# A change to a kernel

A Trainium2 kernel in Tile for eight cores. Each change is traced through the code before it is run; then its result is given, and at the end why.

## The inputs

From the reference program:

~~~python
D_MODEL = 1024
BATCH = 1
SEQ = 1024
DEPTH = 1
D_SSM = 1024
D_ATTN = 1024
D_MIX = D_SSM + D_ATTN
SSM_HEAD_DIM = 64
SSM_HEADS = D_SSM // SSM_HEAD_DIM
SSM_GROUPS = 2
SSM_HPG = SSM_HEADS // SSM_GROUPS
D_STATE = 128
D_CONV = 5
CHUNK = 128
CONV_CH = D_SSM + 2 * SSM_GROUPS * D_STATE
ATTN_HEAD_DIM = 64
ATTN_HEADS = D_ATTN // ATTN_HEAD_DIM
KV_HEADS = 4
Q_PER_KV = ATTN_HEADS // KV_HEADS
WINDOW = 128
BLK = 128
NUM_BUCKETS = 32
MAX_DISTANCE = 128
MAX_EXACT = 8
EPS = 1e-6
NEG_INF = -1e30
PROJ_SIZES = [
    D_SSM,
    CONV_CH,
    2 * SSM_HEADS,
    ATTN_HEADS * ATTN_HEAD_DIM,
    KV_HEADS * ATTN_HEAD_DIM,
    KV_HEADS * ATTN_HEAD_DIM,
    D_ATTN,
]
D_PROJ = int(sum(PROJ_SIZES))
PROJ_SPLITS = [int(s) for s in np.cumsum(PROJ_SIZES)[:-1]]
kernel_name = "hymba_ssd_swa_bidir_layer"
_drawn_inputs = setup_float32
def setup_float32(seed: int = 0) -> dict:
    key = jax.random.key(0)
    ks = jax.random.split(key, 16)
    f32 = jnp.float32
    x = jax.random.normal(ks[0], (BATCH, SEQ, D_MODEL), f32)
    norm_in_g = 1.0 + 0.02 * jax.random.normal(ks[1], (D_MODEL,), f32)
    w_in = jax.random.normal(ks[2], (D_MODEL, D_PROJ), f32) * D_MODEL ** -0.5
    conv_w = jax.random.normal(ks[3], (D_CONV, CONV_CH), f32) * D_CONV ** -0.5
    conv_b = 0.02 * jax.random.normal(ks[4], (CONV_CH,), f32)
    dt0 = jnp.exp(jax.random.uniform(ks[5], (2, SSM_HEADS), f32,
                                     math.log(1e-3), math.log(1e-1)))
    dt_bias = dt0 + jnp.log(-jnp.expm1(-dt0))
    a_log = jnp.log(jax.random.uniform(ks[6], (2, SSM_HEADS), f32, 1.0, 16.0))
    d_skip = 1.0 + 0.1 * jax.random.normal(ks[7], (SSM_HEADS,), f32)
    ssd_norm_g = 1.0 + 0.02 * jax.random.normal(ks[8], (D_SSM,), f32)
    rel_bias = 0.1 * jax.random.normal(ks[9], (NUM_BUCKETS, ATTN_HEADS), f32)
    sink = 0.5 * jax.random.normal(ks[10], (ATTN_HEADS,), f32)
    attn_norm_g = 1.0 + 0.02 * jax.random.normal(ks[11], (D_ATTN,), f32)
    w_out = jax.random.normal(ks[12], (DEPTH, D_MIX, D_MODEL), f32) * D_MIX ** -0.5
    final_norm_g = 1.0 + 0.02 * jax.random.normal(ks[13], (D_MODEL,), f32)
    return {"x": x, "norm_in_g": norm_in_g, "w_in": w_in, "conv_w": conv_w,
            "conv_b": conv_b, "dt_bias": dt_bias, "a_log": a_log, "d_skip": d_skip,
            "ssd_norm_g": ssd_norm_g, "rel_bias": rel_bias, "sink": sink,
            "attn_norm_g": attn_norm_g, "w_out": w_out, "final_norm_g": final_norm_g}
def setup_float32(seed=0):
    import zlib
    import numpy as np
    out = dict(_drawn_inputs(seed))
    spreads = {}
    factors = {'conv_b': 3.514,
     'ssd_norm_g': 6.181,
     'sink': 8.0,
     'attn_norm_g': 5.653,
     'final_norm_g': 2.738}
    for name, (base, spread) in spreads.items():
        noise = np.random.default_rng([zlib.crc32(name.encode()), seed]).standard_normal(out[name].shape)
        drawn = base * np.exp(spread * noise) if base else spread * noise
        out[name] = __import__('jax').numpy.asarray(drawn.astype(out[name].dtype))
    for name, factor in factors.items():
        out[name] = (out[name] * factor).astype(out[name].dtype)
    return out
def setup_inputs():
    return {k: jnp.asarray(v).astype(jnp.bfloat16) for k, v in setup_float32(0).items()}
~~~

## The kernel

This version passes the check below. Parts that the changes do not touch are left out, as marked.

~~~python
import math
import numpy as np
import ml_dtypes
from concourse import mybir
import concourse.bass as bass
from concourse.replica_groups import get_cc_xor_peer_info
BF = mybir.dt.bfloat16
F32 = mybir.dt.float32
ACT = mybir.ActivationFunctionType
ALU = mybir.AluOpType
AX = mybir.AxisListType
ET = mybir.EngineType
GROUPS = [list(range(8))]
EPS = 1e-6
_dbg = None
def dump(name, ap):
    if _dbg is not None:
        _dbg(name, ap)
def input_shard_spec():
    return {"x": (None, ("core_a", "core_b", "hbm"), None)}
def _consts():
    t = np.arange(128)
# ... lines 23 to 42 left out
def kernel(tc, ins, outs):
    nc = tc.nc
    out = outs[0]
    V, S, P, T = nc.vector, nc.scalar, nc.gpsimd, nc.tensor
    cst_d = nc.inline_tensor(_consts(), name="cst_tab")
    vd = nc.dram_tensor("vd_scratch", [16, 512], BF)
# ... lines 49 to 51 left out
    def peer(logical, node, x):
        q = get_cc_xor_peer_info(logical, x, node_id_4=node)
        return dict(pid=q.peer_pid, routing_id=q.peer_routing_id, dma_engine_mask=q.peer_dma_mask)
    def ndma(logical, node, x):
        return bin(peer(logical, node, x)["dma_engine_mask"]).count("1")
    def ring_send(cc, recv, to_next, to_prev):
        for arm in tc.SwitchCoreId([ET.Pool], n=256):
            r = arm.logical % 8
            if r < 7:
                cc.remote_dma(to_next[0], to_next[1], remote_sem=recv, **peer(arm.logical, arm.node_id_4, r ^ (r + 1)))
            if r > 0:
                cc.remote_dma(to_prev[0], to_prev[1], remote_sem=recv, **peer(arm.logical, arm.node_id_4, r ^ (r - 1)))
    def ring_wait(cc, recv, acquire):
        for arm in tc.SwitchCoreId([ET.Pool], n=256):
            r = arm.logical % 8
            n = 0
            for o in (r - 1, r + 1):
                if 0 <= o < 8:
                    n += ndma(arm.logical ^ r ^ o, arm.node_id_4, r ^ o)
            cc.wait_inc(recv, n, acquire=acquire)
    with tc.sbuf_pool(name="sb", bufs=1) as sb, tc.psum_pool(name="ps", bufs=1) as ps, \
            tc.manual_schedule(engines={ET.PE, ET.DVE, ET.Activation, ET.Pool, ET.SP}):
        SHARE = {"every": "dg", "Wo0": "Wbc", "Wo1": "Wxs0", "Wo2": "Wxs1", "Wo3": "Wq0", "Sf": "af", "Sb": "ab",
                 "snd2": "Wkv", "yd": "E", "oat": "xhn",
                 "zs": "gin", "mine": "xn1", "res": "Wz0", "fin": "Wz1", "car": "Wkv", "carb": "xhn2", "gfin": "xs", "gas": "xn1", "th0": "xpre", "th1": "Wq1"}
        def st(shape, dt, name):
            return sb.tile(shape, dt, name=name, tag=SHARE.get(name, name))
        def pa(name, shape=(128, 512), dt=F32):
            return ps.tile(list(shape), dt, name=name, tag="A", bufs=6)
        def pt(name, shape=(128, 1024), dt=BF):
            return ps.tile(list(shape), dt, name=name, tag="T", bufs=2)
        def evac(out_ap, in_ap, eng):
            if eng == "V":
                V.tensor_copy(out=out_ap, in_=in_ap)
            else:
                S.activation(out_ap, in_ap, ACT.Copy)
        def after(inst, dep, why):
            tc.add_manual_dep(inst.ins, dep.ins.name,
                              mybir.DependencyInfo(mybir.DependencyClass.Sync, mybir.DependencyReason.DATA), reason=why)
        chain = []
        def big(eng, **kw):
            d = eng.dma_start(**kw)
            if len(chain) >= 4:
                after(d, chain[-4], "load window")
            chain.append(d)
            return d
        def wload(name, c0, n):
            t = st([128, 8, n], BF, name)
            for hh in range(4):
                big(nc.sync, out=t[:, hh * 2:(hh + 1) * 2, :],
                    in_=w_in[hh * 256:(hh + 1) * 256, c0:c0 + n].rearrange("(k p) c -> p k c", p=128))
            return t
        cst = st([128, 768], BF, "cst")
        oht = st([33, 512], BF, "oht")
        rb = st([33, 16], BF, "rb")
        cwr = st([6, 1536], BF, "cwr")
        cbr = st([1, 1024], BF, "cbr")
        gro = st([1, 1024], BF, "gro")
        gsm = st([16, 128], BF, "gsm")
        small = st([128, 96], BF, "small")
        cst32 = st([128, 4], F32, "cst32")
        P.memset(cst32[:, 0:1], EPS)
        P.memset(cst32[:, 1:2], 1.0)
        P.memset(cst32[:, 2:3], 4.0 * EPS)
        P.memset(cst32[:, 3:4], -0.5)
        NHALF = cst32[:, 3:4]
        P.memset(rb[:], 1.0)
        one_r = st([1, 128], BF, "one_r")
        P.memset(one_r[:], 1.0)
        EPSC = cst32[:, 0:1]
        ONE32 = cst32[:, 1:2]
        xh = st([4, 1024], BF, "xh")
        V.memset(xh[:], 0.0)
        knb = st([128, 2, 512], BF, "knb")
        V.memset(knb[:], 0.0)
        X1 = st([128, 1024], BF, "x1")
        nc.sync.dma_start(out=X1[:], in_=x[0, :, :])
        nc.scalar.dma_start(out=gro[:], in_=ins["norm_in_g"][:].unsqueeze(0))
        nc.sync.dma_start(out=cst[:], in_=cst_d[:, 0:768])
        S.preload_act_table_set("natural_log_exp_and_others")
        nc.scalar.dma_start(out=cwr[0:5, :], in_=ins["conv_w"][:, :])
        nc.scalar.dma_start(out=cwr[5:6, :], in_=ins["conv_b"][:].unsqueeze(0))
        I = cst[:, 0:128]
        ULE = cst[:, 128:256]
        UGE = cst[:, 256:384]
        SGT = cst[:, 384:512]
        SLT = cst[:, 512:640]
        ONES = cst[:, 640:768]
        Wkv = wload("Wkv", 3616, 512)
        Wbc = wload("Wbc", 2048, 544)
        nc.sync.dma_start(out=oht[:], in_=cst_d[0:33, 768:1280])
        nc.sync.dma_start(out=rb[0:32, :], in_=ins["rel_bias"][:, :])
        nc.sync.dma_start(out=small[:, 32:64], in_=ins["a_log"][:, :].flatten().partition_broadcast(128))
        nc.sync.dma_start(out=small[:, 0:32], in_=ins["dt_bias"][:, :].flatten().partition_broadcast(128))
        nc.sync.dma_start(out=cbr[:], in_=ins["conv_b"][0:1024].unsqueeze(0))
        Wxs = [wload("Wxs0", 1024, 512)]
        nc.sync.dma_start(out=small[:, 64:80], in_=ins["d_skip"][:].partition_broadcast(128))
        nc.sync.dma_start(out=small[:, 80:96], in_=ins["sink"][:].partition_broadcast(128))
        nc.sync.dma_start(out=gsm[0:8, :], in_=ins["ssd_norm_g"][:].rearrange("(k p) -> k p", p=128))
        nc.sync.dma_start(out=gsm[8:16, :], in_=ins["attn_norm_g"][:].rearrange("(k p) -> k p", p=128))
        Wxs.append(wload("Wxs1", 1536, 512))
        Wq = [wload("Wq0", 2592, 512)]
        biasT = st([128, 16, 384], BF, "biasT")
        kpad = st([128, 3, 4, 128], BF, "kpad")
        negA = st([128, 32], F32, "negA")
        def rstd_of(dst, ss, n):
            S.activation(dst, ss, ACT.Ln, scale=1.0 / n, bias=EPSC)
            S.activation(dst, dst, ACT.Exp, scale=-0.5)
        junk = st([128, 1024], BF, "junk")
        def normed(src, n, tag):
            ss = st([n, 1], F32, "ss" + tag)
            rs = st([n, 1], F32, "rs" + tag)
            S.activation(junk[0:n, :], src[:], ACT.Square, accum_out=ss[:])
            S.activation(rs[:], ss[:], ACT.Ln, scale=1.0 / 1024, bias=EPSC[0:n])
            S.activation(rs[:], rs[:], ACT.Exp, scale=-0.5)
            return rs
        gin = st([128, 1024], BF, "gin")
        gbs = []
        for i in range(2):
            gb = pa("gb")
            T.matmul(gb[:], one_r[:], gro[:, i * 512:(i + 1) * 512], start=True, stop=True)
            gbs.append(gb)
        for i in range(2):
            evac(gin[:, i * 512:(i + 1) * 512], gbs[i][:], "V")
        rs1 = normed(X1, 128, "1")
        xn1 = st([128, 1024], BF, "xn1")
        V.tensor_tensor(out=xn1[:], in0=X1[:], in1=gin[:], op=ALU.mult)
        cps = pa("cps", (128, 72))
        for t in range(12):
            T.matmul(cps[:, t * 6:(t + 1) * 6], cwr[:, t * 128:(t + 1) * 128], cst[0:6, 0:6], start=True, stop=True)
        cw = st([128, 12, 6], F32, "cw")
        V.tensor_copy(out=cw[:].rearrange("p a b -> p (a b)"), in_=cps[:])
        V.tensor_scalar(out=xn1[:], in0=xn1[:], scalar1=rs1[:], scalar2=None, op0=ALU.mult)
        warm = pa("warm")
        for i in range(3):
            T.matmul(warm[:], I, cst[:, 0:512], start=True, stop=True)
        dg = st([128, 12, 5, 128], BF, "dg")
        def diag(t, eng):
            if eng == "P":
                P.tensor_tensor(out=dg[:, t, :, :], in0=I.unsqueeze(1).to_broadcast([128, 5, 128]),
                                in1=cw[:, t, 0:5].unsqueeze(2).to_broadcast([128, 5, 128]), op=ALU.mult)
                return
            for k in range(5):
                if eng == "V":
                    V.tensor_scalar(out=dg[:, t, k, :], in0=I, scalar1=cw[:, t, k:k + 1], scalar2=None, op0=ALU.mult)
                else:
                    S.activation(dg[:, t, k, :], I, ACT.Copy, scale=cw[:, t, k:k + 1])
        OWN = slice(2, 130)
        HAL = slice(0, 132)
        edge = st([128, 2], F32, "edge")
        for arm in tc.SwitchCoreId([ET.Pool], n=256):
            r = arm.logical % 8
            P.memset(edge[:, 0:1], 1e30 if r == 0 else 0.0)
            P.memset(edge[:, 1:2], 1e30 if r == 7 else 0.0)
        hT = st([128, 8, 132], BF, "hT")
        rcv = st([128, 8, 264], BF, "rcv")
        cm = tc.collective(replica_groups=GROUPS, shared_outs=[xh[:], knb[:], rcv[:]], sems=3)
        cc = cm.__enter__()
        xrecv, krecv, recv = cc.sems
        ring_send(cc, xrecv, (xh[0:2, :], X1[126:128, :]), (xh[2:4, :], X1[0:2, :]))
        ring_wait(cc, xrecv, [xh[:]])
        for t in (10, 11):
            diag(t, "P")
        tp1 = pt("tpx1")
        for k in range(8):
            T.transpose(tp1[:, k * 128:(k + 1) * 128], xn1[:, k * 128:(k + 1) * 128], I)
        tpv = tp1[:].rearrange("p (k s) -> p k s", k=8)
        xhn = st([4, 1024], BF, "xhn")
        rsh = normed(xh, 4, "h")
        evac(hT[:, 0:4, 2:130], tpv[:, 0:4, :], "V")
        evac(hT[:, 4:8, 2:130], tpv[:, 4:8, :], "S")
        V.tensor_tensor(out=xhn[:], in0=xh[:], in1=gin[0:4, :], op=ALU.mult)
        V.tensor_scalar(out=xhn[:], in0=xhn[:], scalar1=rsh[:], scalar2=None, op0=ALU.mult)
        kvs = st([128, 512], BF, "kvs")
        kp = pa("kp", (128, 256))
        for hf in range(2):
            for k in range(8):
                T.matmul(kp[:, hf * 128:(hf + 1) * 128], Wkv[:, k, hf * 128:(hf + 1) * 128], hT[:, k, OWN], start=(k == 0), stop=(k == 7))
        evac(kvs[:, 0:256], kp[:], "S")
        vp = pa("vp", (128, 256))
        for k in range(8):
            T.matmul(vp[:], hT[:, k, OWN], Wkv[:, k, 256:512], start=(k == 0), stop=(k == 7))
        evac(kvs[:, 256:512], vp[:], "S")
        for t in (0, 1, 2, 3):
            diag(t, "P")
        ring_send(cc, krecv, (knb[:, 0, :], kvs[:]), (knb[:, 1, :], kvs[:]))
        P.memset(kpad[:], 0.0)
        S.activation(negA[:], small[:, 32:64], ACT.Exp)
        tph = pt("tph", (128, 32))
        for k in range(8):
            T.transpose(tph[:, k * 4:(k + 1) * 4], xhn[:, k * 128:(k + 1) * 128], I[0:4, 0:4])
        tphv = tph[:].rearrange("p (k s) -> p k s", k=8)
        evac(hT[:, :, 0:2], tphv[:, :, 0:2], "V")
        evac(hT[:, :, 130:132], tphv[:, :, 2:4], "V")
        vps = pa("vps", (16, 512))
        T.matmul(vps[:], rb[:], oht[:], start=True, stop=True)
        vsb = st([16, 512], BF, "vsb")
        dps = pa("dps", (128, 32))
        for k in range(8):
            T.matmul(dps[:], hT[:, k, OWN], Wbc[:, k, 512:544], start=(k == 0), stop=(k == 7))
        u = st([128, 32], F32, "u")
        V.tensor_tensor(out=u[:], in0=dps[:], in1=small[:, 0:32], op=ALU.add)
        nu = st([128, 32], F32, "nu")
        V.scalar_tensor_tensor(out=nu[:], in0=u[:], scalar=-1.0, in1=u[:], op0=ALU.mult, op1=ALU.min)
        eu = st([128, 32], F32, "eu")
        S.activation(eu[:], nu[:], ACT.Exp)
        lu = st([128, 32], F32, "lu")
        S.activation(lu[:], eu[:], ACT.Ln, bias=ONE32)
        diag(4, "S")
        diag(8, "V")
        dt = st([128, 32], F32, "dt")
        V.scalar_tensor_tensor(out=dt[:], in0=u[:], scalar=0.0, in1=lu[:], op0=ALU.max, op1=ALU.add)
        a = st([128, 32], BF, "a")
        V.scalar_tensor_tensor(out=a[:], in0=dt[:], scalar=-1.0, in1=negA[:], op0=ALU.mult, op1=ALU.mult)
        V.tensor_scalar(out=vsb[:], in0=vps[:], scalar1=-1.0, scalar2=None, op0=ALU.mult)
        xpre = st([128, 12, 132], BF, "xpre")
        def proj_pre(tiles, wt, c0, eng):
            pp = pa("pp_pre", (128, 3 * 132))
            n = len(tiles)
            for i, t in enumerate(tiles):
                for k in range(8):
                    T.matmul(pp[:, i * 132:(i + 1) * 132], wt[:, k, c0 + i * 128:c0 + (i + 1) * 128], hT[:, k, HAL],
                             start=(k == 0), stop=(k == 7))
            evac(xpre[:, tiles[0]:tiles[0] + n, :].rearrange("p a b -> p (a b)"), pp[:, 0:n * 132], eng)
        bc = st([128, 4, 128], BF, "bc")
        def conv_bc(i):
            pc = pa("pc", (128, 128))
            for k in range(5):
                T.matmul(pc[:], dg[:, 8 + i, k, :], xpre[:, 8 + i, k:k + 128], start=(k == 0), stop=(k == 4))
            S.activation(bc[:, i, :], pc[:], ACT.Silu, bias=cw[:, 8 + i, 5:6])
        xs = st([128, 1024], BF, "xs")
        def conv_xs(hf):
            pc = pa("pcx")
            T.matmul(pc[:], ONES[0:1, :], cbr[:, hf * 512:(hf + 1) * 512], start=True, stop=False)
            for t in range(4):
                for k in range(5):
                    T.matmul(pc[:, t * 128:(t + 1) * 128], xpre[:, hf * 4 + t, k:k + 128], dg[:, hf * 4 + t, k, :],
                             start=False, stop=(k == 4 and t == 3))
            S.activation(xs[:, hf * 512:(hf + 1) * 512], pc[:], ACT.Silu)
        proj_pre([8, 9], Wbc, 0, "V")
        diag(9, "V")
        proj_pre([10, 11], Wbc, 256, "V")
        cps2 = pa("cps2", (128, 96))
        T.matmul(cps2[:, 0:16], ULE, a[:, 0:16], start=True, stop=True)
        T.matmul(cps2[:, 16:32], UGE, a[:, 16:32], start=True, stop=True)
        T.matmul(cps2[:, 32:64], ONES, a[:], start=True, stop=True)
        T.matmul(cps2[:, 64:80], SGT, a[:, 0:16], start=True, stop=True)
        T.matmul(cps2[:, 80:96], SLT, a[:, 16:32], start=True, stop=True)
        ecs = st([128, 96], F32, "ecs")
        S.activation(ecs[:], cps2[:], ACT.Exp)
        S.preload_act_table_set("silu_and_others")
        af = st([128, 16, 128], BF, "af")
        ab = st([128, 16, 128], BF, "ab")
        def bc128(o, c, m, q, eng):
            hs = slice(q * 8, (q + 1) * 8)
            eng.tensor_tensor(out=o[:, hs, :], in0=a[:, c + q * 8:c + (q + 1) * 8].unsqueeze(2).to_broadcast([128, 8, 128]),
                              in1=m.unsqueeze(1).to_broadcast([128, 8, 128]), op=ALU.mult)
        wd = st([128, 32], F32, "wd")
        bc128(ab, 16, UGE, 0, V)
        V.tensor_tensor(out=wd[:], in0=dt[:], in1=ecs[:, 64:96], op=ALU.mult)
# ... lines 312 to 316 left out
        P.tensor_copy(out=shi, in_=cdv)
        P.tensor_tensor(out=slo, in0=cdv, in1=shi, op=ALU.subtract)
        for t in (5, 6, 7):
            diag(t, "P")
        bc128(af, 0, ULE, 1, P)
        for i in range(4):
            conv_bc(i)
        proj_pre([0, 1, 2], Wxs[0], 0, "V")
        proj_pre([3], Wxs[0], 384, "S")
        proj_pre([4, 5, 6], Wxs[1], 0, "V")
        proj_pre([7], Wxs[1], 384, "S")
        cbp = pa("cbp", (128, 256))
        for g in range(2):
            T.matmul(cbp[:, g * 128:(g + 1) * 128], bc[:, g, :], bc[:, 2 + g, :], start=True, stop=True)
        gps = pa("gps", (128, 16))
        T.matmul(gps[:], gsm[:], cst[0:16, 0:16], start=True, stop=True)
        gcol = st([128, 16], F32, "gcol")
        tpb = pt("tpb", (128, 256))
        for g in range(2):
            T.transpose(tpb[:, g * 128:(g + 1) * 128], bc[:, g, :], I)
        Bsn = st([128, 2, 128], BF, "Bsn")
        V.tensor_copy(out=Bsn[:].rearrange("p a b -> p (a b)"), in_=tpb[:])
        cbf = st([128, 2, 128], BF, "cbf")
        cbb = st([128, 2, 128], BF, "cbb")
        cbv = cbp[:].rearrange("p (g l) -> p g l", g=2)
        V.tensor_tensor(out=cbf[:], in0=cbv, in1=ULE.unsqueeze(1).to_broadcast([128, 2, 128]), op=ALU.mult)
        V.tensor_tensor(out=cbb[:], in0=cbv, in1=UGE.unsqueeze(1).to_broadcast([128, 2, 128]), op=ALU.mult)
        V.tensor_copy(out=gcol[:], in_=gps[:])
# ... lines 345 to 357 left out
        Xbd = st([128, 16, 64], BF, "Xbd")
        def xmul(o, w, c, g, eng):
            hs = slice(g * 8, (g + 1) * 8)
            eng.tensor_tensor(out=o[:, hs, :], in0=xs3[:, hs, :],
                              in1=w[:, c + g * 8:c + (g + 1) * 8].unsqueeze(2).to_broadcast([128, 8, 64]), op=ALU.mult)
        def state(g):
            for di, Xd in ((0, Xfd), (1, Xbd)):
                sp = pa("sp")
                T.matmul(sp[:], Bsn[:, g, :], Xd[:, g * 8:(g + 1) * 8, :].rearrange("p a b -> p (a b)"), start=True, stop=True)
                evac(snd[:, g * 4:(g + 1) * 4, di * 128:(di + 1) * 128], sp[:].rearrange("p (d f) -> p d f", d=4), "VS"[di])
# ... lines 368 to 370 left out
        zs = st([128, 1024], BF, "zs")
        gas = st([128, 1024], BF, "gas")
# ... lines 373 to 376 left out
        QP = {}
        def qproj(hf):
            QP[hf] = qp = pa("qp")
            for j in range(4):
                for k in range(8):
                    T.matmul(qp[:, j * 128:(j + 1) * 128], Wq[hf][:, k, j * 128:(j + 1) * 128], hT[:, k, OWN], start=(k == 0), stop=(k == 7))
        def q_evac(hf):
            qv = QP[hf][:].rearrange("p (a m s) -> p a m s", a=2, m=2)
            for e in range(2):
                for aa in range(2):
                    o_ = qT[aa * 64:(aa + 1) * 64, hf * 4 + e * 2:hf * 4 + e * 2 + 2, :]
                    i_ = qv[e * 64:(e + 1) * 64, aa]
                    if hf == 0:
                        V.tensor_scalar(out=o_, in0=i_, scalar1=-0.125, scalar2=None, op0=ALU.mult)
                    else:
                        S.activation(o_, i_, ACT.Copy, scale=-0.125)
        qproj(0)
        xmul(Xf, dt, 0, 0, P)
        xmul(Xb, dt, 16, 0, P)
        xmul(xsD, small, 64, 0, P)
        state(1)
        q_evac(0)
        inc = cc.remote_dma_broadcast_einops(rcv[:], snd[:], remote_sem=recv, rearrange="R p S f -> S p R f")
        ring_wait(cc, krecv, [knb[:]])
        cc.wait_inc(recv, inc, acquire=[rcv[:]])
        cm.__exit__(None, None, None)
        rdec = st([128, 8, 4], F32, "rdec")
        P.tensor_tensor(out=rdec[:, :, 0:2], in0=rcv[:, :, 256:258], in1=rcv[:, :, 260:262], op=ALU.add)
        P.tensor_tensor(out=rdec[:, ::-1, 2:4], in0=rcv[:, :, 258:260], in1=rcv[:, :, 262:264], op=ALU.add)
        S.preload_act_table_set("exp_and_others")
        E = st([128, 16, 128], BF, "E")
        def e_block(q):
            gp = pa("gp")
            T.matmul(gp[:], SGT, af[:, q * 4:(q + 1) * 4, :].rearrange("p a b -> p (a b)"), start=True, stop=False)
            T.matmul(gp[:], SLT, ab[:, q * 4:(q + 1) * 4, :].rearrange("p a b -> p (a b)"), start=False, stop=True)
            S.activation(E[:, q * 4:(q + 1) * 4, :].rearrange("p a b -> p (a b)"), gp[:], ACT.Exp)
        Sf = st([128, 16, 128], BF, "Sf")
        Sb = st([128, 16, 128], BF, "Sb")
        def s_mul(g):
            hs = slice(g * 8, (g + 1) * 8)
            V.tensor_tensor(out=Sf[:, hs, :], in0=E[:, hs, :], in1=cbf[:, g, :].unsqueeze(1).to_broadcast([128, 8, 128]), op=ALU.mult)
            V.tensor_tensor(out=Sb[:, hs, :], in0=E[:, hs, :], in1=cbb[:, g, :].unsqueeze(1).to_broadcast([128, 8, 128]), op=ALU.mult)
        snd2 = st([128, 8, 256], BF, "snd2")
        V.memset(snd2[:, 0, 0:128], 0.0)
        V.memset(snd2[:, 7, 128:256], 0.0)
        ctmp = st([128, 128], F32, "ctmp")
        def scan_f():
            for c in range(7):
                inc_ = rcv[:, c, 0:128]
                nxt = snd2[:, c + 1, 0:128]
                if c == 0:
                    P.tensor_copy(out=nxt, in_=inc_)
                    continue
                P.tensor_tensor(out=ctmp[:].rearrange("p (h d) -> p h d", h=2), in0=snd2[:, c, 0:128].rearrange("p (h d) -> p h d", h=2),
                                in1=rdec[:, c, 0:2].unsqueeze(2).to_broadcast([128, 2, 64]), op=ALU.mult)
                P.tensor_tensor(out=nxt, in0=ctmp[:], in1=inc_, op=ALU.add)
        def scan_b(lo, hi):
            for c in range(lo, hi):
                inc_ = rcv[:, 7 - c, 128:256]
                if c == 0:
                    V.tensor_copy(out=snd2[:, 6, 128:256], in_=inc_)
                    continue
                for h in range(2):
                    hs = slice(128 + h * 64, 192 + h * 64)
                    V.scalar_tensor_tensor(out=snd2[:, 6 - c, hs], in0=snd2[:, 7 - c, hs], scalar=rdec[:, c, 2 + h:3 + h],
                                           in1=rcv[:, 7 - c, hs], op0=ALU.mult, op1=ALU.add)
        for b, src in ((1, kvs[:, 0:256]), (0, knb[:, 0, 0:256]), (2, knb[:, 1, 0:256])):
            sv = src.rearrange("p (h s) -> p h s", h=2)
            V.tensor_copy(out=kpad[0:64, b, 0::2, :], in_=sv[0:64])
            V.tensor_copy(out=kpad[64:128, b, 1::2, :], in_=sv[64:128])
        vvb = [knb[:, 0, 256:512], kvs[:, 256:512], knb[:, 1, 256:512]]
        yd = st([128, 1024], F32, "yd")
        yps, yos = {}, {}
# ... lines 450 to 452 left out
        def y_diag(g):
            yps[g] = yp = pa("yp")
            T.matmul(yp[:], I, xsD[:, g * 8:(g + 1) * 8, :].rearrange("p a b -> p (a b)"), start=True, stop=False)
            for h in range(8):
                T.matmul(yp[:, h * 64:(h + 1) * 64], Sf[:, g * 8 + h, :], Xf[:, g * 8 + h, :], start=False, stop=False)
                T.matmul(yp[:, h * 64:(h + 1) * 64], Sb[:, g * 8 + h, :], Xb[:, g * 8 + h, :], start=False, stop=False)
        rcv2 = st([128, 8, 256], BF, "rcv2")
        r2v = rcv2[:].rearrange("p c (d f) -> p c d f", d=2)
        def a2a2():
            with tc.collective(replica_groups=GROUPS, shared_outs=[rcv2[:]], sems=1) as cc:
                (recv,) = cc.sems
                inc = cc.remote_dma_broadcast_einops(rcv2[:], snd2[:], remote_sem=recv, rearrange="R p S f -> S p R f")
                xmul(Xf, dt, 0, 1, P)
                xmul(Xb, dt, 16, 1, P)
                xmul(xsD, small, 64, 1, P)
                cc.wait_inc(recv, inc, acquire=[rcv2[:]])
        scan_f()
        every32 = st([128, 4096], F32, "every")
        qproj(1)
        q_evac(1)
        Wo = []
        for i in range(4):
            t = st([128, 4, 1024], BF, f"Wo{i}")
            r0 = i * 512
            for hh in range(4):
                big(nc.sync, out=t[:, hh:hh + 1, :], in_=w_out[0, r0 + hh * 128:r0 + (hh + 1) * 128, :].rearrange("(k p) c -> p k c", p=128))
            Wo.append(t)
        gfin = st([128, 1024], BF, "gfin")
        nc.sync.dma_start(out=gfin[:], in_=ins["final_norm_g"][:].partition_broadcast(128))
        nsk = st([128, 16], F32, "nsk")
        V.tensor_scalar(out=nsk[:], in0=small[:, 80:96], scalar1=-1.0, scalar2=None, op0=ALU.mult)
# ... lines 484 to 491 left out
        SP, LG, PB, PT_, OP = {}, {}, {}, {}, {}
        def hid(i):
            hf, j, aa = heads[i]
            return hf * 8 + aa * 4 + j
        def a_scores(i):
            hf, j, aa = heads[i]
            h = hid(i)
            SP[i] = pa("sps", (128, 384))
            T.matmul(SP[i][:].rearrange("p (b s) -> p b s", b=3), qT[:, hf * 4 + (j % 2) * 2 + j // 2, :], kpad[:, :, hf * 2 + aa, :],
                     start=True, stop=True)
            LG[i] = sb.tile([128, 384], F32, name="lg", tag="lg", bufs=3)
            V.tensor_tensor_reduce(out=LG[i][:], in0=SP[i][:], in1=biasT[:, h, ::-1], scale=1.0, scalar=nsk[:, h:h + 1],
                                   op0=ALU.add, op1=ALU.min, accum_out=nm[:, h:h + 1])
        rd = st([128, 16], F32, "rd")
        ES = {}
        def a_exp(i):
            h = hid(i)
            PB[i] = sb.tile([128, 384], BF, name="pb", tag="pb", bufs=4)
            S.activation(PB[i][:], LG[i][:], ACT.Exp, bias=nm[:, h:h + 1], scale=-1.0, accum_out=den[:, h:h + 1])
            if i % 8 == 7:
                hs = slice(hid(i) // 8 * 8, hid(i) // 8 * 8 + 8)
                es = st([128, 8], F32, f"es{i // 8}")
                V.tensor_tensor(out=es[:], in0=nm[:, hs], in1=nsk[:, hs], op=ALU.subtract)
                S.activation(es[:], es[:], ACT.Exp)
                ES[i // 8] = es
        def es_fin(q):
            hs = slice(hid(q * 8 + 7) // 8 * 8, hid(q * 8 + 7) // 8 * 8 + 8)
            es = ES[q]
            V.tensor_tensor(out=es[:], in0=es[:], in1=den[:, hs], op=ALU.add)
            V.reciprocal(out=rd[:, hs], in_=es[:])
        def a_tr(i):
            tpp = pt("tpp", (128, 384))
            for b in range(3):
                T.transpose(tpp[:, b * 128:(b + 1) * 128], PB[i][:, b * 128:(b + 1) * 128], I)
            PT_[i] = sb.tile([128, 384], BF, name="pT", tag="pT", bufs=4)
            evac(PT_[i][:], tpp[:], "VSV"[i % 3])
# ... lines 528 to 540 left out
        def y_off(g):
            for di in range(2):
                yos[g, di] = yo = pa("yo")
                T.matmul(yo[:].rearrange("p (c f) -> p c f", c=4), bc[:, 2 + g, :], r2v[:, g * 4:(g + 1) * 4, di, :], start=True, stop=True)
        YT = {}
        def y_scale(g):
            tmp = []
            for di in range(2):
                tt = st([128, 8, 64], BF, f"yt{g}{di}")
                V.tensor_tensor(out=tt[:], in0=yos[g, di][:].rearrange("p (h d) -> p h d", h=8),
                                in1=ecs[:, di * 16 + g * 8:di * 16 + g * 8 + 8].unsqueeze(2).to_broadcast([128, 8, 64]), op=ALU.mult)
                tmp.append(tt[:].rearrange("p a b -> p (a b)"))
            YT[g] = tmp
        def y_sum(g):
            y_diag(g)
            for di in range(2):
                T.matmul(yps[g][:], I, YT[g][di], start=False, stop=(di == 1))
        def y_mul(g):
            sl = slice(g * 512, (g + 1) * 512)
            S.activation(yd[:, sl], yps[g][:], ACT.Copy)
            P.tensor_tensor(out=ys[:, sl], in0=yd[:, sl], in1=zs[:, sl], op=ALU.mult)
        ssa = st([128, 2], F32, "ssa")
        ya = oat[:].rearrange("p a b -> p (a b)")
        GP, TH = {}, {}
        def g_mm(i, ks):
            W = (Wz + Wga)[i]
            if ks == 0:
                GP[i] = pa("gap")
            for k in range(ks * 4, ks * 4 + 4):
                T.matmul(GP[i][:], hT[:, k, OWN], W[:, k, :], start=(k == 0), stop=(k == 7))
        def g_tanh(i):
            TH[i] = st([128, 512], F32, f"th{i % 2}")
            S.activation(TH[i][:], GP[i][:], ACT.Tanh, scale=0.5)
        def g_silu2(i):
            dst = (zs, gas)[i // 2]
            V.scalar_tensor_tensor(out=dst[:, i % 2 * 512:(i % 2 + 1) * 512], in0=TH[i][:], scalar=1.0, in1=GP[i][:], op0=ALU.add, op1=ALU.mult)
        def a_gate(hf):
            sl = slice(hf * 512, (hf + 1) * 512)
            V.tensor_tensor(out=ya[:, sl], in0=ya[:, sl], in1=gas[:, sl], op=ALU.mult)
            S.activation(junk[:, sl], ya[:, sl], ACT.Square, accum_out=ssa[:, hf:hf + 1])
        def y_gate(g):
            sl = slice(g * 512, (g + 1) * 512)
            S.activation(junk[:, sl], ys[:, sl], ACT.Square, accum_out=sss[:, g:g + 1])
            P.tensor_scalar(out=rs_[:, g:g + 1], in0=sss[:, g:g + 1], scalar1=1.0 / 512, scalar2=4.0 * EPS, op0=ALU.mult, op1=ALU.add)
            P.tensor_tensor(out=rs_[:, g:g + 1], in0=rs_[:, g:g + 1], in1=NHALF, op=ALU.pow)
            P.tensor_tensor(out=ys[:, sl], in0=ys[:, sl], in1=rs_[:, g:g + 1].to_broadcast([128, 512]), op=ALU.mult)
        yT = [st([128, 8, 128], BF, f"yT{i}") for i in range(2)]
        oacc, aacc = [], []
        res = st([128, 1024], F32, "res")
        def o_tr(which, y, ks, engs):
# ... lines 591 to 595 left out
            for e in engs:
                if e == "S":
                    S.activation(yT[which][:, k, :], tv[:, k, :], ACT.Copy, scale=gcol[:, which * 8 + k:which * 8 + k + 1])
                    k += 1
                else:
                    V.tensor_tensor(out=yT[which][:, k:k + e, :], in0=tv[:, k:k + e, :],
                                    in1=gcol[:, which * 8 + k:which * 8 + k + e].unsqueeze(2).to_broadcast([128, e, 128]), op=ALU.mult)
                    k += e
        def o_x():
            oacc.extend([pa("oacc0"), pa("oacc1")])
            for i in range(2):
                T.matmul(oacc[i][:], I, X1[:, i * 512:(i + 1) * 512], start=True, stop=False)
        def o_mm(i, ks):
            for k in ks:
                T.matmul(oacc[i][:], yT[0][:, k, :], Wo[k // 4][:, k % 4, i * 512:(i + 1) * 512], start=False, stop=(k == 7))
        def o_res(i):
            S.activation(res[:, i * 512:(i + 1) * 512], oacc[i][:], ACT.Copy)
        def a_mm(i, ks):
            if not aacc:
                aacc.extend([pa("aacc0"), pa("aacc1")])
            for k in ks:
                T.matmul(aacc[i][:], yT[1][:, k, :], Wo[2 + k // 4][:, k % 4, i * 512:(i + 1) * 512], start=(k == 0), stop=(k == 7))
        L1, L2, L3 = 1, 3, 5
        fill = {}
        def at(i, f, *a):
            fill.setdefault(i, []).append(lambda: f(*a))
        at(0, e_block, 0)
        at(0, e_block, 1)
        at(1, scan_b, 0, 4)
        at(1, e_block, 2)
        at(2, scan_b, 4, 7)
        at(1, e_block, 3)
        at(2, a2a2)
        at(2, lambda: P.memset(every32[:], 0.0))
        at(3, s_mul, 0)
        at(5, s_mul, 1)
        at(9, es_fin, 0)
        at(17, es_fin, 1)
        for i, u in enumerate((2, 4, 6, 10)):
# ... lines 635 to 648 left out
        at(15, y_gate, 1)
        at(15, o_tr, 1, ya, range(0, 4), (4,))
        at(16, o_tr, 0, ys, range(0, 4), (4,))
        at(17, o_x)
        at(17, o_mm, 0, range(0, 4))
        at(17, o_tr, 0, ys, range(4, 8), (4,))
        at(18, o_mm, 1, range(0, 4))
        at(19, o_mm, 0, range(4, 8))
        at(20, o_mm, 1, range(4, 8))
        at(20, a_mm, 0, range(4))
        at(20, a_mm, 1, range(4))
        at(20, o_res, 0)
        at(20, o_res, 1)
        for i in range(16 + L3):
            if i < 16:
# ... lines 664 to 680 left out
        V.tensor_tensor(out=ra[:], in0=ssa[:, 0:1], in1=ssa[:, 1:2], op=ALU.add)
# ... lines 682 to 685 left out
        fin = st([128, 1024], F32, "fin")
        mine = st([128, 1024], BF, "mine")
        HV = [slice(0, 512), slice(512, 1024)]
# ... lines 689 to 692 left out
        V.tensor_scalar(out=fr[:], in0=fs[:, 0:1], scalar1=1.0 / 1024, scalar2=EPS, op0=ALU.mult, op1=ALU.add)
# ... lines 694 to 698 left out
        V.tensor_scalar(out=mine[:, HV[0]], in0=t32[:, HV[0]], scalar1=fr[:], scalar2=None, op0=ALU.mult)
# ... lines 700 to 702 left out
        with tc.collective(replica_groups=GROUPS, shared_outs=[every], sems=4) as cc:
            sems = cc.sems
            for arm in tc.SwitchCoreId([ET.Pool], n=256):
                r = arm.logical % 8
                if r == 0:
                    cc.wait_entry_barrier(synchronizes=[every])
                    continue
                for c in range(4):
                    cc.remote_dma(every[:, c, r, :], mine[:, c * 256:(c + 1) * 256], remote_sem=sems[c], **peer(arm.logical, arm.node_id_4, r))
            nc.sync.dma_start(out=outr[:, :, 0, :], in_=mine[:].rearrange("p (c f) -> p c f", c=4))
            for c in range(4):
                for arm in tc.SwitchCoreId([ET.Pool], n=256):
                    if arm.logical % 8 == 0:
                        total = sum(ndma(arm.logical ^ k, arm.node_id_4, k) for k in range(1, 8))
                        cc.wait_inc(sems[c], total, acquire=[every[:, c]])
                nc.sync.dma_start(out=outr[:, c, 1:8, :], in_=every[:, c, 1:8, :])
~~~

## The check

Each version is built for the chip and then run in the instruction-level simulator with its race detector on. The run must end, and the outputs must be finite and agree with the reference within bounds. A version can fail by a data race, a semaphore race, a deadlock, NaN or inf, wrong values, a read of memory that it has not written, or a refusal by the build. The simulator fills memory that was never written with NaN and refuses most reads of bytes that still belong to an earlier tile. Tile gives a tile its slot at its first write; tiles of one tag take their slots in the order in which the code first writes them, while other ready work may be reordered; a deadlock over slots is found when the kernel is built.

## Change 1, to the kernel above

~~~diff
--- before.py
+++ after.py
@@ -73,7 +73,7 @@
             tc.manual_schedule(engines={ET.PE, ET.DVE, ET.Activation, ET.Pool, ET.SP}):
         SHARE = {"every": "dg", "Wo0": "Wbc", "Wo1": "Wxs0", "Wo2": "Wxs1", "Wo3": "Wq0", "Sf": "af", "Sb": "ab",
                  "snd2": "Wkv", "yd": "E", "oat": "xhn",
-                 "zs": "gin", "mine": "xn1", "res": "Wz0", "fin": "Wz1", "car": "Wkv", "carb": "xhn2", "gfin": "xs", "gas": "xn1", "th0": "xpre", "th1": "Wq1"}
+                 "mine": "xn1", "res": "Wz0", "fin": "Wz1", "car": "Wkv", "carb": "xhn2", "gfin": "xs", "gas": "xn1", "th0": "xpre", "th1": "Wq1"}
         def st(shape, dt, name):
             return sb.tile(shape, dt, name=name, tag=SHARE.get(name, name))
         def pa(name, shape=(128, 512), dt=F32):
@@ -106,7 +106,7 @@
         rb = st([33, 16], BF, "rb")
         cwr = st([6, 1536], BF, "cwr")
         cbr = st([1, 1024], BF, "cbr")
-        gro = st([1, 1024], BF, "gro")
+        gin = st([8, 128], BF, "gin")
         gsm = st([16, 128], BF, "gsm")
         small = st([128, 96], BF, "small")
         cst32 = st([128, 4], F32, "cst32")
@@ -116,8 +116,6 @@
         P.memset(cst32[:, 3:4], -0.5)
         NHALF = cst32[:, 3:4]
         P.memset(rb[:], 1.0)
-        one_r = st([1, 128], BF, "one_r")
-        P.memset(one_r[:], 1.0)
         EPSC = cst32[:, 0:1]
         ONE32 = cst32[:, 1:2]
         xh = st([4, 1024], BF, "xh")
@@ -126,23 +124,23 @@
         V.memset(knb[:], 0.0)
         X1 = st([128, 1024], BF, "x1")
         nc.sync.dma_start(out=X1[:], in_=x[0, :, :])
-        nc.scalar.dma_start(out=gro[:], in_=ins["norm_in_g"][:].unsqueeze(0))
+        nc.scalar.dma_start(out=gin[:], in_=ins["norm_in_g"][:].rearrange("(k p) -> k p", p=128))
         nc.sync.dma_start(out=cst[:], in_=cst_d[:, 0:768])
-        S.preload_act_table_set("natural_log_exp_and_others")
         nc.scalar.dma_start(out=cwr[0:5, :], in_=ins["conv_w"][:, :])
         nc.scalar.dma_start(out=cwr[5:6, :], in_=ins["conv_b"][:].unsqueeze(0))
+        S.preload_act_table_set("natural_log_exp_and_others")
         I = cst[:, 0:128]
         ULE = cst[:, 128:256]
         UGE = cst[:, 256:384]
         SGT = cst[:, 384:512]
         SLT = cst[:, 512:640]
         ONES = cst[:, 640:768]
+        Wbc = wload("Wbc", 2048, 544)
+        nc.sync.dma_start(out=small[:, 32:64], in_=ins["a_log"][:, :].flatten().partition_broadcast(128))
+        nc.sync.dma_start(out=small[:, 0:32], in_=ins["dt_bias"][:, :].flatten().partition_broadcast(128))
         Wkv = wload("Wkv", 3616, 512)
-        Wbc = wload("Wbc", 2048, 544)
         nc.sync.dma_start(out=oht[:], in_=cst_d[0:33, 768:1280])
         nc.sync.dma_start(out=rb[0:32, :], in_=ins["rel_bias"][:, :])
-        nc.sync.dma_start(out=small[:, 32:64], in_=ins["a_log"][:, :].flatten().partition_broadcast(128))
-        nc.sync.dma_start(out=small[:, 0:32], in_=ins["dt_bias"][:, :].flatten().partition_broadcast(128))
         nc.sync.dma_start(out=cbr[:], in_=ins["conv_b"][0:1024].unsqueeze(0))
         Wxs = [wload("Wxs0", 1024, 512)]
         nc.sync.dma_start(out=small[:, 64:80], in_=ins["d_skip"][:].partition_broadcast(128))
@@ -153,6 +151,7 @@
         Wq = [wload("Wq0", 2592, 512)]
         biasT = st([128, 16, 384], BF, "biasT")
         kpad = st([128, 3, 4, 128], BF, "kpad")
+        V.memset(kpad[:], 0.0)
         negA = st([128, 32], F32, "negA")
         def rstd_of(dst, ss, n):
             S.activation(dst, ss, ACT.Ln, scale=1.0 / n, bias=EPSC)
@@ -165,26 +164,31 @@
             S.activation(rs[:], ss[:], ACT.Ln, scale=1.0 / 1024, bias=EPSC[0:n])
             S.activation(rs[:], rs[:], ACT.Exp, scale=-0.5)
             return rs
-        gin = st([128, 1024], BF, "gin")
-        gbs = []
+        ss1 = st([128, 2], F32, "ss1")
+        rs1 = st([128, 1], F32, "rs1")
+        S.activation(junk[:, 0:512], X1[:, 0:512], ACT.Square, accum_out=ss1[:, 0:1])
+        V.tensor_tensor_reduce(out=junk[:, 512:1024], in0=X1[:, 512:1024], in1=X1[:, 512:1024], scale=1.0, scalar=0.0,
+                               op0=ALU.mult, op1=ALU.add, accum_out=ss1[:, 1:2])
+        V.tensor_scalar(out=ss1[:, 1:2], in0=ss1[:, 1:2], scalar1=1.0 / 1024, scalar2=EPS, op0=ALU.mult, op1=ALU.add)
+        S.activation(rs1[:], ss1[:, 0:1], ACT.Ln, scale=1.0 / 1024, bias=ss1[:, 1:2])
+        S.activation(rs1[:], rs1[:], ACT.Exp, scale=-0.5)
+        xn1 = st([128, 1024], BF, "xn1")
         for i in range(2):
-            gb = pa("gb")
-            T.matmul(gb[:], one_r[:], gro[:, i * 512:(i + 1) * 512], start=True, stop=True)
-            gbs.append(gb)
+            V.tensor_scalar(out=xn1[:, i * 512:(i + 1) * 512], in0=X1[:, i * 512:(i + 1) * 512], scalar1=rs1[:], scalar2=None, op0=ALU.mult)
+        warm = pa("warm")
         for i in range(2):
-            evac(gin[:, i * 512:(i + 1) * 512], gbs[i][:], "V")
-        rs1 = normed(X1, 128, "1")
-        xn1 = st([128, 1024], BF, "xn1")
-        V.tensor_tensor(out=xn1[:], in0=X1[:], in1=gin[:], op=ALU.mult)
+            T.matmul(warm[:], I, cst[:, 0:512], start=True, stop=True)
+        gip = pa("gip", (128, 8))
+        T.matmul(gip[:], gin[:], cst[0:8, 0:8], start=True, stop=True)
+        gI = st([128, 8], F32, "gI")
+        V.tensor_copy(out=gI[:], in_=gip[:])
+        tp1 = pt("tpx1")
+        for k in range(8):
+            T.transpose(tp1[:, k * 128:(k + 1) * 128], xn1[:, k * 128:(k + 1) * 128], I)
         cps = pa("cps", (128, 72))
         for t in range(12):
             T.matmul(cps[:, t * 6:(t + 1) * 6], cwr[:, t * 128:(t + 1) * 128], cst[0:6, 0:6], start=True, stop=True)
         cw = st([128, 12, 6], F32, "cw")
-        V.tensor_copy(out=cw[:].rearrange("p a b -> p (a b)"), in_=cps[:])
-        V.tensor_scalar(out=xn1[:], in0=xn1[:], scalar1=rs1[:], scalar2=None, op0=ALU.mult)
-        warm = pa("warm")
-        for i in range(3):
-            T.matmul(warm[:], I, cst[:, 0:512], start=True, stop=True)
         dg = st([128, 12, 5, 128], BF, "dg")
         def diag(t, eng):
             if eng == "P":
@@ -212,43 +216,24 @@
         ring_wait(cc, xrecv, [xh[:]])
         for t in (10, 11):
             diag(t, "P")
-        tp1 = pt("tpx1")
-        for k in range(8):
-            T.transpose(tp1[:, k * 128:(k + 1) * 128], xn1[:, k * 128:(k + 1) * 128], I)
         tpv = tp1[:].rearrange("p (k s) -> p k s", k=8)
+        V.tensor_tensor(out=hT[:, 0:5, 2:130], in0=tpv[:, 0:5, :], in1=gI[:, 0:5].unsqueeze(2).to_broadcast([128, 5, 128]), op=ALU.mult)
+        for k in range(5, 8):
+            S.activation(hT[:, k, 2:130], tpv[:, k, :], ACT.Copy, scale=gI[:, k:k + 1])
+        V.tensor_copy(out=cw[:].rearrange("p a b -> p (a b)"), in_=cps[:])
         xhn = st([4, 1024], BF, "xhn")
         rsh = normed(xh, 4, "h")
-        evac(hT[:, 0:4, 2:130], tpv[:, 0:4, :], "V")
-        evac(hT[:, 4:8, 2:130], tpv[:, 4:8, :], "S")
-        V.tensor_tensor(out=xhn[:], in0=xh[:], in1=gin[0:4, :], op=ALU.mult)
-        V.tensor_scalar(out=xhn[:], in0=xhn[:], scalar1=rsh[:], scalar2=None, op0=ALU.mult)
-        kvs = st([128, 512], BF, "kvs")
-        kp = pa("kp", (128, 256))
-        for hf in range(2):
-            for k in range(8):
-                T.matmul(kp[:, hf * 128:(hf + 1) * 128], Wkv[:, k, hf * 128:(hf + 1) * 128], hT[:, k, OWN], start=(k == 0), stop=(k == 7))
-        evac(kvs[:, 0:256], kp[:], "S")
-        vp = pa("vp", (128, 256))
+        V.tensor_scalar(out=xhn[:], in0=xh[:], scalar1=rsh[:], scalar2=None, op0=ALU.mult)
+        S.activation(negA[:], small[:, 32:64], ACT.Exp)
+        dps = pa("dps", (128, 32))
         for k in range(8):
-            T.matmul(vp[:], hT[:, k, OWN], Wkv[:, k, 256:512], start=(k == 0), stop=(k == 7))
-        evac(kvs[:, 256:512], vp[:], "S")
-        for t in (0, 1, 2, 3):
-            diag(t, "P")
-        ring_send(cc, krecv, (knb[:, 0, :], kvs[:]), (knb[:, 1, :], kvs[:]))
-        P.memset(kpad[:], 0.0)
-        S.activation(negA[:], small[:, 32:64], ACT.Exp)
+            T.matmul(dps[:], hT[:, k, OWN], Wbc[:, k, 512:544], start=(k == 0), stop=(k == 7))
         tph = pt("tph", (128, 32))
         for k in range(8):
             T.transpose(tph[:, k * 4:(k + 1) * 4], xhn[:, k * 128:(k + 1) * 128], I[0:4, 0:4])
         tphv = tph[:].rearrange("p (k s) -> p k s", k=8)
-        evac(hT[:, :, 0:2], tphv[:, :, 0:2], "V")
-        evac(hT[:, :, 130:132], tphv[:, :, 2:4], "V")
-        vps = pa("vps", (16, 512))
-        T.matmul(vps[:], rb[:], oht[:], start=True, stop=True)
-        vsb = st([16, 512], BF, "vsb")
-        dps = pa("dps", (128, 32))
-        for k in range(8):
-            T.matmul(dps[:], hT[:, k, OWN], Wbc[:, k, 512:544], start=(k == 0), stop=(k == 7))
+        for c0, c1, d0 in ((0, 2, 0), (2, 4, 130)):
+            V.tensor_tensor(out=hT[:, :, d0:d0 + 2], in0=tphv[:, :, c0:c1], in1=gI[:].unsqueeze(2).to_broadcast([128, 8, 2]), op=ALU.mult)
         u = st([128, 32], F32, "u")
         V.tensor_tensor(out=u[:], in0=dps[:], in1=small[:, 0:32], op=ALU.add)
         nu = st([128, 32], F32, "nu")
@@ -257,13 +242,11 @@
         S.activation(eu[:], nu[:], ACT.Exp)
         lu = st([128, 32], F32, "lu")
         S.activation(lu[:], eu[:], ACT.Ln, bias=ONE32)
-        diag(4, "S")
         diag(8, "V")
         dt = st([128, 32], F32, "dt")
         V.scalar_tensor_tensor(out=dt[:], in0=u[:], scalar=0.0, in1=lu[:], op0=ALU.max, op1=ALU.add)
         a = st([128, 32], BF, "a")
         V.scalar_tensor_tensor(out=a[:], in0=dt[:], scalar=-1.0, in1=negA[:], op0=ALU.mult, op1=ALU.mult)
-        V.tensor_scalar(out=vsb[:], in0=vps[:], scalar1=-1.0, scalar2=None, op0=ALU.mult)
         xpre = st([128, 12, 132], BF, "xpre")
         def proj_pre(tiles, wt, c0, eng):
             pp = pa("pp_pre", (128, 3 * 132))
@@ -291,6 +274,20 @@
         proj_pre([8, 9], Wbc, 0, "V")
         diag(9, "V")
         proj_pre([10, 11], Wbc, 256, "V")
+        kvs = st([128, 512], BF, "kvs")
+        kp = pa("kp", (128, 256))
+        for hf in range(2):
+            for k in range(8):
+                T.matmul(kp[:, hf * 128:(hf + 1) * 128], Wkv[:, k, hf * 128:(hf + 1) * 128], hT[:, k, OWN], start=(k == 0), stop=(k == 7))
+        evac(kvs[:, 0:256], kp[:], "S")
+        vp = pa("vp", (128, 256))
+        for k in range(8):
+            T.matmul(vp[:], hT[:, k, OWN], Wkv[:, k, 256:512], start=(k == 0), stop=(k == 7))
+        evac(kvs[:, 256:512], vp[:], "S")
+        diag(4, "V")
+        for t in (0, 1, 2, 3):
+            diag(t, "P")
+        ring_send(cc, krecv, (knb[:, 0, :], kvs[:]), (knb[:, 1, :], kvs[:]))
         cps2 = pa("cps2", (128, 96))
         T.matmul(cps2[:, 0:16], ULE, a[:, 0:16], start=True, stop=True)
         T.matmul(cps2[:, 16:32], UGE, a[:, 16:32], start=True, stop=True)
@@ -321,6 +318,10 @@
         bc128(af, 0, ULE, 1, P)
         for i in range(4):
             conv_bc(i)
+        vps = pa("vps", (16, 512))
+        T.matmul(vps[:], rb[:], oht[:], start=True, stop=True)
+        vsb = st([16, 512], BF, "vsb")
+        V.tensor_scalar(out=vsb[:], in0=vps[:], scalar1=-1.0, scalar2=None, op0=ALU.mult)
         proj_pre([0, 1, 2], Wxs[0], 0, "V")
         proj_pre([3], Wxs[0], 384, "S")
         proj_pre([4, 5, 6], Wxs[1], 0, "V")
@@ -386,18 +387,19 @@
                 for aa in range(2):
                     o_ = qT[aa * 64:(aa + 1) * 64, hf * 4 + e * 2:hf * 4 + e * 2 + 2, :]
                     i_ = qv[e * 64:(e + 1) * 64, aa]
-                    if hf == 0:
-                        V.tensor_scalar(out=o_, in0=i_, scalar1=-0.125, scalar2=None, op0=ALU.mult)
-                    else:
-                        S.activation(o_, i_, ACT.Copy, scale=-0.125)
+                    S.activation(o_, i_, ACT.Copy, scale=-0.125)
         qproj(0)
+        ring_wait(cc, krecv, [knb[:]])
+        for b, src in ((1, kvs[:, 0:256]), (0, knb[:, 0, 0:256]), (2, knb[:, 1, 0:256])):
+            sv = src.rearrange("p (h s) -> p h s", h=2)
+            P.tensor_copy(out=kpad[0:64, b, 0::2, :], in_=sv[0:64])
+            P.tensor_copy(out=kpad[64:128, b, 1::2, :], in_=sv[64:128])
         xmul(Xf, dt, 0, 0, P)
         xmul(Xb, dt, 16, 0, P)
         xmul(xsD, small, 64, 0, P)
+        q_evac(0)
         state(1)
-        q_evac(0)
         inc = cc.remote_dma_broadcast_einops(rcv[:], snd[:], remote_sem=recv, rearrange="R p S f -> S p R f")
-        ring_wait(cc, krecv, [knb[:]])
         cc.wait_inc(recv, inc, acquire=[rcv[:]])
         cm.__exit__(None, None, None)
         rdec = st([128, 8, 4], F32, "rdec")
@@ -412,10 +414,10 @@
             S.activation(E[:, q * 4:(q + 1) * 4, :].rearrange("p a b -> p (a b)"), gp[:], ACT.Exp)
         Sf = st([128, 16, 128], BF, "Sf")
         Sb = st([128, 16, 128], BF, "Sb")
-        def s_mul(g):
+        def s_mul(g, eng):
             hs = slice(g * 8, (g + 1) * 8)
-            V.tensor_tensor(out=Sf[:, hs, :], in0=E[:, hs, :], in1=cbf[:, g, :].unsqueeze(1).to_broadcast([128, 8, 128]), op=ALU.mult)
-            V.tensor_tensor(out=Sb[:, hs, :], in0=E[:, hs, :], in1=cbb[:, g, :].unsqueeze(1).to_broadcast([128, 8, 128]), op=ALU.mult)
+            eng.tensor_tensor(out=Sf[:, hs, :], in0=E[:, hs, :], in1=cbf[:, g, :].unsqueeze(1).to_broadcast([128, 8, 128]), op=ALU.mult)
+            eng.tensor_tensor(out=Sb[:, hs, :], in0=E[:, hs, :], in1=cbb[:, g, :].unsqueeze(1).to_broadcast([128, 8, 128]), op=ALU.mult)
         snd2 = st([128, 8, 256], BF, "snd2")
         V.memset(snd2[:, 0, 0:128], 0.0)
         V.memset(snd2[:, 7, 128:256], 0.0)
@@ -440,10 +442,6 @@
                     hs = slice(128 + h * 64, 192 + h * 64)
                     V.scalar_tensor_tensor(out=snd2[:, 6 - c, hs], in0=snd2[:, 7 - c, hs], scalar=rdec[:, c, 2 + h:3 + h],
                                            in1=rcv[:, 7 - c, hs], op0=ALU.mult, op1=ALU.add)
-        for b, src in ((1, kvs[:, 0:256]), (0, knb[:, 0, 0:256]), (2, knb[:, 1, 0:256])):
-            sv = src.rearrange("p (h s) -> p h s", h=2)
-            V.tensor_copy(out=kpad[0:64, b, 0::2, :], in_=sv[0:64])
-            V.tensor_copy(out=kpad[64:128, b, 1::2, :], in_=sv[64:128])
         vvb = [knb[:, 0, 256:512], kvs[:, 256:512], knb[:, 1, 256:512]]
         yd = st([128, 1024], F32, "yd")
         yps, yos = {}, {}
@@ -465,6 +463,7 @@
                 xmul(Xf, dt, 0, 1, P)
                 xmul(Xb, dt, 16, 1, P)
                 xmul(xsD, small, 64, 1, P)
+                s_mul(1, P)
                 cc.wait_inc(recv, inc, acquire=[rcv2[:]])
         scan_f()
         every32 = st([128, 4096], F32, "every")
@@ -601,15 +600,15 @@
                     V.tensor_tensor(out=yT[which][:, k:k + e, :], in0=tv[:, k:k + e, :],
                                     in1=gcol[:, which * 8 + k:which * 8 + k + e].unsqueeze(2).to_broadcast([128, e, 128]), op=ALU.mult)
                     k += e
-        def o_x():
-            oacc.extend([pa("oacc0"), pa("oacc1")])
-            for i in range(2):
-                T.matmul(oacc[i][:], I, X1[:, i * 512:(i + 1) * 512], start=True, stop=False)
         def o_mm(i, ks):
+            if not oacc:
+                oacc.extend([pa("oacc0"), pa("oacc1")])
             for k in ks:
-                T.matmul(oacc[i][:], yT[0][:, k, :], Wo[k // 4][:, k % 4, i * 512:(i + 1) * 512], start=False, stop=(k == 7))
+                T.matmul(oacc[i][:], yT[0][:, k, :], Wo[k // 4][:, k % 4, i * 512:(i + 1) * 512], start=(k == 0), stop=(k == 7))
         def o_res(i):
-            S.activation(res[:, i * 512:(i + 1) * 512], oacc[i][:], ACT.Copy)
+            sl = slice(i * 512, (i + 1) * 512)
+            S.activation(res[:, sl], oacc[i][:], ACT.Copy)
+            P.tensor_tensor(out=res[:, sl], in0=res[:, sl], in1=X1[:, sl], op=ALU.add)
         def a_mm(i, ks):
             if not aacc:
                 aacc.extend([pa("aacc0"), pa("aacc1")])
@@ -626,9 +625,7 @@
         at(2, scan_b, 4, 7)
         at(1, e_block, 3)
         at(2, a2a2)
-        at(2, lambda: P.memset(every32[:], 0.0))
-        at(3, s_mul, 0)
-        at(5, s_mul, 1)
+        at(3, s_mul, 0, V)
         at(9, es_fin, 0)
         at(17, es_fin, 1)
         for i, u in enumerate((2, 4, 6, 10)):
@@ -649,7 +646,6 @@
         at(15, y_gate, 1)
         at(15, o_tr, 1, ya, range(0, 4), (4,))
         at(16, o_tr, 0, ys, range(0, 4), (4,))
-        at(17, o_x)
         at(17, o_mm, 0, range(0, 4))
         at(17, o_tr, 0, ys, range(4, 8), (4,))
         at(18, o_mm, 1, range(0, 4))
@@ -657,6 +653,7 @@
         at(20, o_mm, 1, range(4, 8))
         at(20, a_mm, 0, range(4))
         at(20, a_mm, 1, range(4))
+        at(18, lambda: P.memset(every32[:], 0.0))
         at(20, o_res, 0)
         at(20, o_res, 1)
         for i in range(16 + L3):
~~~

### Trace

1. The hunks, in order.
   - `SHARE` loses `"zs": "gin"`, so `zs` gets its own tag.
   - `gro` [1,1024] becomes `gin` [8,128]; `one_r` goes.
   - The `norm_in_g` load becomes (k p) -> k p, and the table preload moves down. `Wbc`, `a_log` and `dt_bias` load before `Wkv`.
   - `kpad` is zeroed early on VectorE.
   - Input norm: `ss1` [128,2], `rs1`, `xn1` without the gain, `gip` in PSUM tag A, `gI` [128,8]. `tp1` transposes move up. The copy of `cps` into `cw` leaves its place.
   - After `diag(10)` and `diag(11)`: `hT` is scaled by `gI`, then the copy into `cw` appears. `xhn` loses its gain. The K/V projection moves down, `dps` moves up, and the halo gets `gI`.
   - `diag(4)` goes from ScalarE to VectorE, later. `vps`/`vsb` move after `conv_bc`.
   - K/V block, diags 0 to 3 and `ring_send` on `krecv` follow `proj_pre([10, 11])`.
   - `q_evac` is all on ScalarE. The `krecv` wait and the `kpad` copies (now GpSimd) come before `xmul`.
   - `s_mul` takes an engine; group 1 runs on GpSimd inside `a2a2`.
   - `o_x` goes; `o_mm` starts at k == 0; `o_res` adds `X1` on GpSimd. The `every32` memset moves to step 18.

2. Space. Before: `gin` 2048 + `gro` 2048 + `one_r` 256 bytes per partition. After: `gin` 256 + `zs` 2048 + `gI` 32 + `ss1` 8 bytes. The total falls, so space closes.

3. Does the gain land on the right column? `T.matmul(gip[:], gin[:], cst[0:8, 0:8])` has K=8, M=128, N=8, and gives `gin` transposed, provided `cst[:, 0:128]` is the identity, as its name `I` and the transposes use it (the table in `_consts` is left out). Then `gI[p, k]` is gain k*128+p. `tpv[:, k, s]` holds channel k*128+p of token s. k = 0, 4 and 7 all match; VectorE does 0 to 4 and ScalarE 5 to 7. `tp1` and `gip` are in PSUM, and only VectorE and ScalarE read them. The VectorE product has one PSUM input, which the Trainium skill's PSUM page permits. The halo columns get the same factor on both sides, d0 = 0 and 130, over 8 x 2 elements.

4. Is `rs1` right? Column 0 of `ss1` is the sum of squares over 0:512, column 1 over 512:1024. Column 1 becomes sum/1024 + EPS. `Ln(ss1[:,0]/1024 + ss1[:,1])` followed by Exp with -0.5 gives the full rstd. Both accumulators are fp32 in separate 4-byte words, and the junk halves are disjoint. The arithmetic holds.

5. Who writes `cw` before each read? The tile is made by `cw = st([128, 12, 6], F32, "cw")`. After the change the lines that follow it are `dg = st(...)`, `def diag`, `edge`, `hT`, `rcv`, the collective's opening, `ring_send` on `xrecv` and `ring_wait(cc, xrecv, [xh[:]])`. None writes `cw`. Next:
   `for t in (10, 11): diag(t, "P")`
   whose body issues `P.tensor_tensor(out=dg[:, t, :, :], ..., in1=cw[:, t, 0:5].unsqueeze(2)...)`.
   For t=10 it reads `cw[:, 10, 0:5]`, for t=11 `cw[:, 11, 0:5]`.

6. Could the copy still stand ahead of those calls? The old line `V.tensor_copy(out=cw[:].rearrange("p a b -> p (a b)"), in_=cps[:])` right under the `st` call is deleted. The only new one stands after `S.activation(hT[:, k, 2:130], ...)`, which is below the diag loop. `diag` is executed when called, not deferred as the `fill` lambdas are. So the first accesses of `cw` in traced order are two GpSimd reads, and its first write comes afterwards on VectorE.

7. Could the framework turn that into a read-after-write wait? Dependencies come from the access history as the instructions are traced. At `diag(10)` the history of `cw` is empty, so there is no producer to wait for. The later copy sees the two reads as earlier ones, so it is ordered behind them, not ahead. Under `manual_schedule` GpSimd keeps its own order. No schedule therefore gives these reads the conv weights. The tile does not even own a slot, since that comes at its first write. The bytes read are unwritten or not `cw`'s. This is a definite fault, on all cores.

8. The later users: `diag(8, "V")`, `diag(9, "V")`, `diag(4, "V")`, diags 0 to 3 and 5 to 7, and the bias in `conv_bc` all follow the copy, so they read proper data. Only taps 10 and 11 of `dg` are bad; `conv_bc(2)` and `conv_bc(3)` would carry them on into `bc`.

9. PSUM tag A slots. Early order: warm, gip, cps, dps, pp_pre(8,9), pp_pre(10,11), then kp on warm's slot, vp on gip's, cps2 on cps's. warm has no reader, gip is read by the `gI` copy, and cps by the `cw` copy. Each release precedes and does not depend on the reusing matmul. No cycle appears here.

10. `krecv`: `ring_send` comes after `kvs` is written; the wait comes before the `kpad` copies and acquires `knb`. `xrecv` and `recv` are other semaphores, so the counts do not mix. `kpad` is zeroed by VectorE before GpSimd overwrites halves of it, and that order is tracked in traced order. GpSimd reads only SBUF there.

11. `s_mul(1, P)` at step 2 first writes `Sf` and `Sb` on the slots of `af` and `ab`. The last readers are `e_block` 0 to 3, queued at steps 0 and 1, and these also make `E[:, 8:16]`. `s_mul(0, V)` at step 3 writes the other half. `y_diag` comes through left-out schedule lines. Nothing blocks.

12. Output: `start=(k == 0)` at step 17 (i=0) and step 18 (i=1) opens each accumulator in its own bank, and k=7 closes it. `res` then adds `X1` in SBUF on GpSimd, replacing the identity matmul. The values agree. `every32` is zeroed at 18, inside the 21 trips, before the final collective and after all `dg` readers.

13. Weighing: the remaining hunks keep values and order in the printed lines. The read of `cw` by `diag(10, "P")` and `diag(11, "P")` before any write is certain on every schedule and is met early, before any output. The forecast is a read of memory not yet written. A refusal by the builder for reading a tile with no slot, or NaN seen later, are the less likely forms.

Verdict before the run: it reads memory that it has not written, or goes out of bounds (chance of passing: 3 in 100).

### Result

The version read memory that it had not written, or went out of bounds.

~~~text
concourse.bass_interp.WorkerFailure: Worker process crashed during simulation: 2 (exit code 1), 6 (exit code 1)
Worker 2 raised RuntimeError: Attempt to read data for sbuf tensor cw_205 (id: 31) accessed memory that's uninitialized
(The other workers' errors are in this exception's `raised`, and on stderr.)
~~~

## Trying a fix

Steps 5 to 7 found this fault: the message's tensor `cw` (cw_205, id 31) is the one that `diag(10, "P")` and `diag(11, "P")` read ahead of its copy from `cps`. Workers 2 and 6 crashed; the text prints worker 2's error only. The repair must trace both calls below that copy.

~~~diff
--- before.py
+++ after.py
@@ -215,6 +215,4 @@
         ring_send(cc, xrecv, (xh[0:2, :], X1[126:128, :]), (xh[2:4, :], X1[0:2, :]))
         ring_wait(cc, xrecv, [xh[:]])
-        for t in (10, 11):
-            diag(t, "P")
         tpv = tp1[:].rearrange("p (k s) -> p k s", k=8)
         V.tensor_tensor(out=hT[:, 0:5, 2:130], in0=tpv[:, 0:5, :], in1=gI[:, 0:5].unsqueeze(2).to_broadcast([128, 5, 128]), op=ALU.mult)
@@ -222,4 +220,6 @@
             S.activation(hT[:, k, 2:130], tpv[:, k, :], ACT.Copy, scale=gI[:, k:k + 1])
         V.tensor_copy(out=cw[:].rearrange("p a b -> p (a b)"), in_=cps[:])
+        for t in (10, 11):
+            diag(t, "P")
         xhn = st([4, 1024], BF, "xhn")
         rsh = normed(xh, 4, "h")
~~~

Every printed `diag` call now follows the only write of `cw`, so GpSimd waits for VectorE's copy, which needs only `cps`, `tp1` and `gI`. None of those depends on GpSimd's two products, so no cycle arises. Tiles, slots, space and semaphore counts stay as they were, and VectorE's order is that of the change. What remains is a fault that the early crash hid, in the moved K/V block, `s_mul(1, P)` or left-out lines; none shows in the printed code. Chance of passing: 85 in 100.

The patched version passed the check.

The run confirms that tracing both calls below the copy from `cps` cures the fault, and no second fault showed; the patched version was not run on a chip. The rest of the change stays. The change itself had put the copy behind VectorE's `hT` product; the patch makes `diag(10, "P")` and `diag(11, "P")` wait for that copy. Placing the copy directly under `cw = st(...)` would be another place to mend. No run tested the other hunks alone.

## Why change 1 failed

The rule comes from the code and the message: for engine reads like these two GpSimd products, the bytes of a tile that are read must be written, in traced order, before that read. Before the change the copy directly below `cw = st(...)` stood above the `diag` loop and protected it.

A chip would compute wrong values too: the code gives GpSimd no wait for the copy, so `dg[:, 10]` and `dg[:, 11]` come from leftover bytes. This was not run on a chip.

The trace in hindsight. The forecast was right, and steps 5 to 7 decided it. Recounted: tag A has 6 slots, filled by `warm`, `gip`, `cps`, `dps` and two `pp_pre`, so `kp` takes the slot of `warm`; 16 + 5 gives 21 trips, so step 18 runs. Step 8 misnames what is bad: 10 and 11 are channel tiles of `dg`, each with five taps. Step 3 rested on `_consts` for the identity, and step 11 on left-out schedule lines for `y_diag`. The failing run settles the `cw` doubt. The patched version keeps the reordered gain, `krecv`, `s_mul` and `o_mm` code, so the check accepts them together.

To carry over. When a change moves the copy that fills a tile, list every helper call that reads the tile, such as `diag`, and confirm in traced order that none now stands above the copy, because Tile makes no wait on a write that it has not yet seen.
